# A change to a kernel

A Trainium2 kernel in raw Bass. Each change is traced through the code before it is run; then its result is given, and at the end why.

## The inputs

From the reference program:

~~~python
D_MODEL = 2048
BATCH = 1
SEQ = 512
DEPTH = 1
DEC_BATCH = 1
DEC_SEQ = 64
PAST_LEN = 128
CHUNK = 64
N_META = 16
HEAD_DIM = 64
MIX_WIDTH = D_MODEL
FOX_WIDTH = MIX_WIDTH // 2
SWA_WIDTH = MIX_WIDTH - FOX_WIDTH
N_FOX_HEADS = FOX_WIDTH // HEAD_DIM
N_SWA_HEADS = SWA_WIDTH // HEAD_DIM
N_SWA_KV = N_SWA_HEADS // 4
SWA_GROUP = N_SWA_HEADS // N_SWA_KV
SWA_KV_WIDTH = N_SWA_KV * HEAD_DIM
WINDOW = 128
WINDOW_CHUNKS = WINDOW // CHUNK
N_BUCKETS = 32
MAX_DISTANCE = 128
Q_BLOCK = 128
ALPHA = (2 * DEPTH) ** 0.25
BETA = (8 * DEPTH) ** -0.25
LN_EPS = 1e-5
NEG = -1e30
SCALE = HEAD_DIM ** -0.5
SPLIT_SIZES = (FOX_WIDTH, FOX_WIDTH, FOX_WIDTH, FOX_WIDTH, N_FOX_HEADS,
               SWA_WIDTH, SWA_KV_WIDTH, SWA_KV_WIDTH, SWA_WIDTH)
IN_COLS = sum(SPLIT_SIZES)
kernel_name = "hybrid_fox_swa_streaming_step"
_drawn_inputs = setup_inputs
def setup_inputs(seed: int = 0) -> dict:
    key = jax.random.key(seed)
    ks = jax.random.split(key, 16)
    swa_len = min(WINDOW, PAST_LEN)
    f32 = jnp.float32
    return {
        "x_prompt": jax.random.normal(ks[0], (BATCH, SEQ, D_MODEL), f32),
        "x_sample": jax.random.normal(ks[1], (DEC_BATCH, DEC_SEQ, D_MODEL), f32),
        "cache_fox_k": jax.random.normal(ks[2], (DEPTH, DEC_BATCH, PAST_LEN, N_FOX_HEADS, HEAD_DIM), f32),
        "cache_fox_v": jax.random.normal(ks[3], (DEPTH, DEC_BATCH, PAST_LEN, N_FOX_HEADS, HEAD_DIM), f32),
        "cache_fox_logf": jax.nn.log_sigmoid(2.0 + jax.random.normal(ks[4], (DEPTH, DEC_BATCH, PAST_LEN, N_FOX_HEADS), f32)),
        "cache_swa_k": jax.random.normal(ks[5], (DEPTH, DEC_BATCH, swa_len, N_SWA_KV, HEAD_DIM), f32),
        "cache_swa_v": jax.random.normal(ks[6], (DEPTH, DEC_BATCH, swa_len, N_SWA_KV, HEAD_DIM), f32),
        "meta_tokens": jax.random.normal(ks[7], (N_META, D_MODEL), f32),
        "w_in": jax.random.normal(ks[8], (DEPTH, D_MODEL, IN_COLS), f32) * D_MODEL ** -0.5,
        "b_forget": 2.0 + 0.5 * jax.random.normal(ks[9], (DEPTH, N_FOX_HEADS), f32),
        "swa_sinks": 0.5 * jax.random.normal(ks[10], (DEPTH, N_SWA_HEADS), f32),
        "rel_bias": 0.1 * jax.random.normal(ks[11], (N_BUCKETS, N_SWA_HEADS), f32),
        "w_out": jax.random.normal(ks[12], (DEPTH, MIX_WIDTH, D_MODEL), f32) * (MIX_WIDTH ** -0.5 * BETA),
        "ln_g": 1.0 + 0.05 * jax.random.normal(ks[13], (DEPTH, D_MODEL), f32),
        "ln_b": 0.02 * jax.random.normal(ks[14], (DEPTH, D_MODEL), f32),
    }
def setup_inputs(seed=0):
    import zlib
    import numpy as np
    out = dict(_drawn_inputs(seed))
    spreads = {}
    factors = {'cache_fox_k': 4.382,
     'cache_fox_v': 3.027,
     'cache_fox_logf': 8.0,
     'swa_sinks': 52.661,
     'rel_bias': 24.237,
     'ln_b': 2.793}
    for name, (base, spread) in spreads.items():
        noise = np.random.default_rng([zlib.crc32(name.encode()), seed]).standard_normal(out[name].shape)
        drawn = base * np.exp(spread * noise) if base else spread * noise
        out[name] = __import__('jax').numpy.asarray(drawn.astype(out[name].dtype))
    for name, factor in factors.items():
        out[name] = (out[name] * factor).astype(out[name].dtype)
    return out
~~~

## The kernel

This version passes the check below. Parts that the changes do not touch are left out, as marked.

~~~python
from contextlib import ExitStack
import numpy as np
import concourse.bass as bass
from concourse import mybir
F32 = mybir.dt.float32
F32R = mybir.dt.float32r
ALU = mybir.AluOpType
ACT = mybir.ActivationFunctionType
AX = mybir.AxisListType.X
P = 128
D_MODEL = 2048
SEQ, DEC_SEQ, PAST, N_META = 512, 64, 128, 16
HD, CHUNK = 64, 64
N_HEADS = 16
WINDOW = 128
N_BUCKETS, MAX_DISTANCE = 32, 128
SCALE = HD ** -0.5
# ... lines 18 to 20 left out
KO = D_MODEL // P
TOK = N_META + SEQ + DEC_SEQ
NQ = SEQ + DEC_SEQ
NEW = N_META + SEQ
C_LEN = NEW + PAST + DEC_SEQ
C_SAMPLE = NEW
FOX_PAIRS = SWA_PAIRS = N_HEADS // 2
PAIRS = FOX_PAIRS + SWA_PAIRS
KV_SETS = FOX_PAIRS + 2
PROJ_TILES = 4 * FOX_PAIRS + 2 * 2 + 2 * SWA_PAIRS
NT = D_MODEL // 512
OUT_TILES = 4 * NT
W_TILES = PROJ_TILES + OUT_TILES
W_LEN = KO * P
X_PARTS = 8
# ... lines 36 to 41 stand in the diff
UNITS = [(index, head) for index in range(5) for head in range(2)]
QTILE = [3, 2, 1, 0, 4]
V_NEW, V_CACHE = 5, 6
def t5_bucket(rel):
    half, exact = N_BUCKETS // 2, N_BUCKETS // 4
    n = abs(rel)
# ... lines 48 to 53 left out
def bias_runs():
    buckets = [t5_bucket(i - 255) for i in range(REL)]
    cuts = [0] + [i for i in range(1, REL) if buckets[i] != buckets[i - 1]] + [REL]
    return [(a, b, buckets[a]) for a, b in zip(cuts, cuts[1:])]
class Fox:
# ... lines 59 to 63 left out
    def first(u):
# ... lines 65 to 98 left out
class Stretch:
    def __init__(self, tiles, n0, own=None, pair=None, kv=None, kind=None, g=None, kvs=None,
                 turn_before=None, keep=False, first=False, final=False):
        self.tiles, self.n0, self.own, self.pair, self.kv = tiles, n0, own, pair, kv
        self.kind, self.g, self.kvs = kind, g, kvs
        self.turn_before, self.keep, self.first, self.final = turn_before, keep, first, final
# ... lines 105 to 111 left out
            score, turn, value = [[min(u + c, self.steps - 1) for u in range(10)] for c in (1, 4, 7)]
        self.score_at, self.turn_at, self.value_at = score, turn, value
        self.out_at = None if kind is None or keep else value[-1] + 2
        self.before_at = 0 if final else 2
# ... lines 116 to 126 stand in the diff
        return 6 if self.final else 4 + p % 2
    def value_bank(self, u):
        return 7 if self.final else 6 + u % 2
    def heads_bank(self, part):
        return (6 if self.final else 4) + part
def build(nc, xT, w_all, w_ff, b_f, lf_cache, k_cache, v_cache, sinks, rel, keep_k, keep_v,
          x_p, x_s, ln_g, ln_b, y_p, y_s, fkT, fvT, lf_out, skT, svT, kept_k, kept_v):
    ctx = ExitStack()
    with ctx:
        place = [(nc.sbuf_base + 63) // 64 * 64]
        def sb(name, shape, dt, at=None):
            size = int(np.prod(shape[1:])) * 4
            if at is None:
                at = place[0]
                place[0] += (size + 31) // 32 * 32
            return nc.alloc_sbuf_tensor_at(name, shape, dt, offset=at)
        def sem(name):
            return ctx.enter_context(nc.semaphore(name))
        xh = sb("xh", [P, KO, TOK], F32R)
        xl = sb("xl", [P, KO, TOK], F32R)
        w_raw_at = place[0]
        w_raw = [sb(f"w_raw{i}", [P, W_LEN], F32) for i in range(2)]
        wh = [sb(f"wh{i}", [P, W_LEN], F32R) for i in range(2)]
        wl = [sb(f"wl{i}", [P, W_LEN], F32R) for i in range(2)]
        stage_at = place[0]
        x_raw = sb("x_raw", [P, KO, TOK], F32)
        mixT = sb("mixT", [P, KO, TOK], F32, at=stage_at)
        rows = sb("rows", [P, MT, D_MODEL], F32, at=stage_at)
        attention_at = place[0] = stage_at + MT * D_MODEL * 4
        cqp = sb("cqp", [P, 5, 2], F32)
        kT = sb("kT", [P, TOK], F32)
        vT = sb("vT", [P, TOK], F32)
        qT = sb("qT", [P, NQ], F32)
        kc = sb("kc", [P, PAST], F32)
# ... lines 161 to 166 stand in the diff
        g_tmp = sb("g_tmp", [P, 2, NQ // 2], F32)
        cq = sb("cq", [P, 5, N_HEADS], F32)
        ident = sb("ident", [P, P], F32)
        causal = sb("causal", [P, P], F32)
        cT = sb("cT", [N_HEADS, C_LEN], F32)
        sink = sb("sink", [P, N_HEADS], F32)
        small = sb("small", [P, 64], F32)
        bf = sb("bf", [N_HEADS, 1], F32)
# ... lines 175 to 181 stand in the diff
        ones = cbc[0:16, 0, 0:TOK]
        lfT = kT[0:16, :]
        more_at, norm_at = attention_at, attention_at + 4 * 4 * W_LEN
        wh += [sb(f"wh{2 + i}", [P, W_LEN], F32R, at=more_at + 2 * i * 4 * W_LEN) for i in range(2)]
        wl += [sb(f"wl{2 + i}", [P, W_LEN], F32R, at=more_at + (2 * i + 1) * 4 * W_LEN) for i in range(2)]
# ... lines 187 to 190 left out
        gain = sb("gain", [P, D_MODEL], F32, at=w_raw_at)
        shift = sb("shift", [P, D_MODEL], F32, at=w_raw_at + 4 * W_LEN)
        ps = ctx.enter_context(nc.psum_tensor("ps", [P, 8, 512], F32))
        T_BANK, O_BANK = 4, 6
        c_rows = nc.dram_tensor("c_rows", [N_HEADS, C_LEN], F32, kind="Internal").ap()
# ... lines 196 to 207 stand in the diff
        bias_made, bias_stored, bias_copied = sem("bias_made"), sem("bias_stored"), sem("bias_copied")
        constants, ones_made = sem("constants"), sem("ones_made")
        row_terms_loaded = sem("row_terms_loaded")
        k_cached, v_cached = sem("k_cached"), sem("v_cached")
        k_stored, v_stored, kept_stored = sem("k_stored"), sem("v_stored"), sem("kept_stored")
        pair_terms = sem("pair_terms")
        silu_tanh = sem("silu_tanh")
        scored, score_read, masked, max_ready = sem("scored"), sem("score_read"), sem("masked"), sem("max_ready")
        max_raw, exp_done, sink_done, total_done, recip_done = (
            sem(n) for n in ("max_raw", "exp_done", "sink_done", "total_done", "recip_done"))
        turned, turned_read = sem("turned"), sem("turned_read")
        valued, value_read = sem("valued"), sem("value_read")
        heads_turned, gated = sem("heads_turned"), sem("gated")
# ... lines 221 to 229 left out
        def whole(engine, run):
# ... lines 231 to 233 left out
            for m in range(2):
                first, n0 = FOX_PAIRS + 4 * m, 4 * FOX_PAIRS + 10 * m
                run(Stretch("vgqk", n0, own=Swa, pair=first, kv=FOX_PAIRS + m, kind=Swa if m else Fox,
                            g=first - 1, kvs=FOX_PAIRS + m, turn_before=first - 2 if m else None, keep=True))
                with engine.Fori(first + 1, first + 4) as g:
                    run(Stretch("gq", 2 * g + (n0 + 2 - 2 * first), own=Swa, pair=g, kind=Swa, g=g - 1,
                                kvs=FOX_PAIRS + m + 1, turn_before=g - 2, keep=True))
            run(Stretch("", PROJ_TILES, kind=Swa, g=PAIRS - 1, kvs=KV_SETS, turn_before=PAIRS - 2, final=True))
        def span(kind_of_tile, h):
# ... lines 243 to 248 stand in the diff
                weights(PROJ_TILES + t + 1, (t + 1) % 2, r // 2, out_free(0, t + 1) if t else None)
        def out_free(nt, q, back=2):
            before, a = divmod(q - back, 4)
            return (out_summed, MT * (nt + before + 1)) if a == 3 else (out_tile_done, 3 * (nt + before) + a + 1)
# ... lines 253 to 256 left out
            return (MT + m) % 8
        def row_range(m):
            return slice(0, P) if m < 4 else slice(P - DEC_SEQ, P)
# ... lines 260 to 278 stand in the diff
                sp.dma_start(dst[:], src.partition_broadcast(P)).then_inc(norm_loaded, 16)
            for m in range(MT):
                for half in range(2):
                    c = slice(half * (D_MODEL // 2), (half + 1) * (D_MODEL // 2))
                    sp.wait_ge(normed, 2 * m + half + 1)
                    out = y_p[m * P:(m + 1) * P, c] if m < 4 else y_s[:, c]
                    sp.dma_start(out, rows[row_range(m), m, c]).then_inc(y_stored, 16)
# ... lines 286 to 294 stand in the diff
            nc.gpsimd.memset(causal[:], 0.0).then_inc(constants, 1)
            pool.wait_ge(constants, 2)
            nc.gpsimd.memset(bias[0:CHUNK, :, 3 * CHUNK:], NEG).then_inc(constants, 1)
            pool.wait_ge(constants, 3)
            nc.gpsimd.memset(bias[CHUNK:P, :, 0:CHUNK], NEG).then_inc(constants, 1)
            pool.wait_ge(constants, 4)
            nc.gpsimd.affine_select(out=ident[:], in_=ident[:], compare_op=ALU.not_equal, fill=1.0, base=0,
                                    pattern=[[-1, P]], channel_multiplier=1).then_inc(constants, 1)
            nc.gpsimd.affine_select(out=causal[:], in_=causal[:], compare_op=ALU.is_ge, fill=NEG, base=0,
                                    pattern=[[-1, P]], channel_multiplier=1).then_inc(constants, 1)
            pool.wait_ge(bias_made, 1)
            pool.dma_start(rel_rows, bias_rows).then_inc(bias_stored, 16)
            pool.wait_ge(c_ready, 3)
# ... lines 308 to 311 left out
            def load_bias(g):
                for i, (a, b, lo, hi) in enumerate(((0, CHUNK, 0, 3 * CHUNK), (CHUNK, P, CHUNK, 2 * P))):
                    base = rel_copies[bass.ds(2 * g - 2 * FOX_PAIRS, 2), a, P - 1 - a + lo:P - a + lo]
                    src = bass.AP(tensor=base.tensor, offset=base.offset,
# ... lines 316 to 361 left out
            for m in range(MT):
# ... lines 363 to 366 left out
                src = x_p[m * P:(m + 1) * P, :] if m < 4 else x_s
                pool.dma_start(rows[row_range(m), m, :], src).then_inc(rows_loaded, 16)
            for s, n in ((v_stored, KV_SETS), (k_stored, KV_SETS), (kept_stored, 2), (lf_stored, 1)):
                pool.wait_ge(s, 16 * n)
        @block.scalar
        def _(act):
# ... lines 373 to 379 stand in the diff
                nc.scalar.activation(wh[slot][:, a:a + W_LEN // 2], w_raw[raw][:, a:a + W_LEN // 2],
                                     ACT.Copy).then_inc(w_high, 1)
            def evacuate(st, k, h):
                tile, n = st.tiles[k], st.n0 + k
                act.wait_ge(projected[h], n + 1)
                first, width = span(tile, h)
                src = ps[:, st.bank(k, h), 0:width]
                if tile == "g":
                    nc.scalar.activation(g_tmp[:, h, :], src, ACT.Tanh, scale=0.5).then_inc(silu_tanh, 1)
                elif tile == "q":
                    nc.scalar.activation(qT[:, first - N_META:first - N_META + width], src, ACT.Copy,
                                         scale=SCALE).then_inc(evacuated[h], 1)
                else:
                    dst, stored = (kT, k_stored) if tile == "k" else (vT, v_stored)
                    if h == 0 and st.kind is not None:
                        act.wait_ge(stored, 16 * st.kv)
                    if h == 0 and st.first and tile == "k":
                        act.wait_ge(lf_stored, 16)
                    nc.scalar.activation(dst[:, first:first + width], src, ACT.Copy).then_inc(evacuated[h], 1)
            def probabilities(st, u):
                index, head = UNITS[u]
                tile, slot, n = QTILE[index], u % 5, 10 * st.g + u + 1
# ... lines 402 to 409 left out
            def keep_turned(st, u):
# ... lines 411 to 415 left out
                for i, piece in enumerate(st.kind.blocks(tile)):
                    p = st.kind.first(u) + i
                    act.wait_ge(turned, st.kind.base(st.g) + p + 1)
                    bank = st.turn_bank(p)
                    j = 0
                    while j < len(piece):
# ... lines 422 to 425 left out
                        src = ps[0:w, bank, j * P:k * P].rearrange("p (b q) -> p b q", q=P)[:, :, 0:q]
                        ins = nc.scalar.activation(pt[0:w, u % 2, b + j:b + k, 0:q], src, ACT.Copy)
                        j = k
                    ins.then_inc(turned_read, 1)
                    b += len(piece)
            def normalize(st, u):
                index, head = UNITS[u]
                slot, n = u % 5, 10 * st.g + u + 1
                q = P if QTILE[index] < 4 else DEC_SEQ
                act.wait_ge(valued, n)
# ... lines 436 to 448 stand in the diff
                    if r == 0 and 1 <= k <= len(st.tiles):
                        evacuate(st, k - 1, 1)
# ... lines 451 to 457 stand in the diff
                        keep_turned(st, u)
                    for u in st.at(st.value_at, s - 1):
                        normalize(st, u)
                    if st.final:
# ... lines 462 to 477 stand in the diff
            with act.Fori(1, NT - 1) as nt:
                for q in range(1, 5):
                    for half in range(2):
                        weights_high(PROJ_TILES + 4 * nt + q, q % 4, half, out_free(nt, q))
# ... lines 482 to 491 left out
        def _(dve):
            def weights_low(n, slot, half, free=None):
                dve.wait_ge(w_high, 2 * n + half + 1)
                a = slice(half * (W_LEN // 2), (half + 1) * (W_LEN // 2))
                nc.vector.tensor_tensor(wl[slot][:, a], w_raw[slot % 2][:, a], wh[slot][:, a].bitcast(F32),
                                        ALU.subtract).then_inc(w_low, 1)
            def silu(st, k, h):
                dve.wait_ge(silu_tanh, 2 * st.pair + h + 1)
                nc.vector.scalar_tensor_tensor(out=at_pair(st.pair, h * (NQ // 2), NQ // 2), in0=g_tmp[:, h, :],
                                               scalar=1.0, in1=ps[:, st.bank(k, h), 0:NQ // 2], op0=ALU.add,
                                               op1=ALU.mult).then_inc(evacuated[h], 1)
# ... lines 503 to 551 left out
            def reciprocals(st, u):
                slot, n = u % 5, 10 * st.g + u + 1
# ... lines 554 to 562 left out
                nc.vector.reciprocal(rc, t).then_inc(recip_done, 1)
            def gate_heads(st, g):
                for i, (first, width) in enumerate(((0, SEQ), (SEQ, DEC_SEQ))):
                    dve.wait_ge(heads_turned, 2 * g + i + 1)
                    m = at_pair(g, first, width)
                    nc.vector.scalar_tensor_tensor(out=m, in0=ps[:, st.heads_bank(i), 0:width], scalar=0.5, in1=m,
                                                   op0=ALU.mult, op1=ALU.mult).then_inc(gated, 1)
            def keep_values(st):
                for i, (rows_, b0, n, bank, j) in enumerate(((N_META, 0, 1, 0, 0), (P, 1, 3, 0, 1),
                                                           (P, 4, 1, 1, 0), (DEC_SEQ, 5, 1, 1, 1))):
                    dve.wait_ge(v_turned, 2 * st.kv + bank + 1)
# ... lines 574 to 579 stand in the diff
                                        ALU.subtract).then_inc(mix_low, 1)
            def run(st):
                if st.final:
# ... lines 583 to 589 stand in the diff
                    if r == 0 and 1 <= k <= len(st.tiles) and st.tiles[k - 1] == "g":
# ... lines 591 to 596 stand in the diff
                        reciprocals(st, u)
                    if st.turn_before is not None and s == st.before_at:
                        gate_heads(st, st.turn_before)
                    if s == st.out_at:
                        gate_heads(st, st.g)
                    if s == st.v_at:
                        keep_values(st)
                    if st.final:
# ... lines 605 to 658 stand in the diff
                return rows[row_range(m), m, bass.ds(nt * 512, 512)]
            def add_residual(nt, m, bank):
                dve.wait_ge(out_summed, MT * nt + m + 1)
                row = at_column_tile(m, nt)
                nc.vector.scalar_tensor_tensor(out=row, in0=row, scalar=ALPHA, in1=ps[row_range(m), bank, :],
                                               op0=ALU.mult, op1=ALU.add).then_inc(residual, 1)
# ... lines 665 to 686 left out
            for m in range(MT):
# ... lines 688 to 694 left out
                nc.vector.reciprocal(rstd[r, 1, m:m + 1], rstd[r, 0, m:m + 1]).then_inc(rstd_ready, 1)
                dve.wait_ge(norm_loaded, 32)
                halves = [slice(i * (D_MODEL // 2), (i + 1) * (D_MODEL // 2)) for i in range(2)]
                for c in halves:
                    nc.vector.scalar_tensor_tensor(out=rows[r, m, c], in0=rows[r, m, c], scalar=moments[r, m, 0:1],
                                                   in1=gain[r, c], op0=ALU.subtract,
                                                   op1=ALU.mult).then_inc(centred, 1)
                dve.wait_ge(rstd_ready, m + 1)
                for i, c in enumerate(halves):
                    dve.wait_ge(centred, 2 * m + i + 1)
                    nc.vector.scalar_tensor_tensor(out=rows[r, m, c], in0=rows[r, m, c], scalar=rstd[r, 1, m:m + 1],
                                                   in1=shift[r, c], op0=ALU.mult, op1=ALU.add).then_inc(normed, 1)
# ... lines 707 to 727 stand in the diff
                q = P if tile < 4 else DEC_SEQ
                if u == 0:
                    for h in range(2):
                        pe.wait_ge(evacuated[h], st.n0)
# ... lines 732 to 737 left out
                elif st.kind is Swa and tile:
                    first = N_META + P * (tile - 1)
# ... lines 740 to 742 left out
                for i, piece in enumerate(pieces):
# ... lines 744 to 748 left out
                    for key, at in piece:
                        ins = nc.tensor.matmul(ps[0:q, st.score_bank(p), at:at + key.shape[1]], query, key,
                                               start=True, stop=True)
                    ins.then_inc(scored, 1)
            def turn(st, u):
                index, head = UNITS[u]
# ... lines 755 to 797 left out
            def turn_values(st):
# ... lines 799 to 802 left out
                for bank, blocks in enumerate((((0, N_META), (N_META, P), (N_META + P, P), (N_META + 2 * P, P)),
                                               ((N_META + 3 * P, P), (NEW, DEC_SEQ)))):
                    for j, (first, w) in enumerate(blocks):
                        ins = nc.tensor.transpose(ps[0:w, T_BANK + bank, j * P:(j + 1) * P],
                                                  vT[:, first:first + w], ident[:])
                    ins.then_inc(v_turned, 1)
            def out_group(tile, slot, ko, m, bank):
# ... lines 810 to 812 left out
                for i, (a, b) in enumerate(((xh, wh), (xh, wl), (xl, wh))):
                    ins = nc.tensor.matmul(ps[:, bank, :], a[:, ko, q0:q0 + P], b[slot][:, w],
# ... lines 815 to 820 left out
            def out_step(s):
                for i in range(GROUPS * s, GROUPS * (s + 1)):
# ... lines 823 to 826 left out
                    if ko == 0:
                        if m < 2:
                            pe.wait_ge(evacuated[m], PROJ_TILES)
                        else:
                            pe.wait_ge(score_read if m < 4 else turned_read, Swa.base(PAIRS - 1))
                    ins = out_group(t, t % 2, ko, m, m)
                    if ko == KO - 1:
                        ins.then_inc(out_summed, 1)
# ... lines 835 to 841 stand in the diff
                    for u in st.at(st.turn_at, s):
                        turn(st, u)
                    for u in st.at(st.score_at, s):
                        score(st, u)
                    if st.turn_before is not None and s == st.before_at:
                        turn_heads(st, st.turn_before)
                    if s == st.out_at:
                        turn_heads(st, st.g)
                    if s == st.v_at:
# ... lines 851 to 875 stand in the diff
                    q = ko // 4
                    out_chunk_waits(4 * nt + q, ko)
                    for m in range(MT):
                        if ko == 0:
                            pe.wait_ge(residual, MT * (nt - 1) + m + 1)
                        ins = out_group(4 * nt + q, q, ko, m, m)
                        if ko == KO - 1:
                            ins.then_inc(out_summed, 1)
                        elif ko % 4 == 3 and m == MT - 1:
                            ins.then_inc(out_tile_done, 1)
            for m in range(MT):
                if last_bank(m) < MT:
                    pe.wait_ge(residual, MT * (NT - 2) + last_bank(m) + 1)
                for ko in range(KO):
                    if m == 0:
                        out_chunk_waits(4 * (NT - 1) + ko // 4, ko)
                    ins = out_group(4 * (NT - 1) + ko // 4, ko // 4, ko, m, last_bank(m))
# ... lines 893 to 898 left out
def kernel(x_prompt, x_sample, cache_fox_k, cache_fox_v, cache_fox_logf, cache_swa_k, cache_swa_v,
# ... lines 900 to 903 left out
    width = N_HEADS * HD
    kv_width = width // 4
    start = np.cumsum([0, width, width, width, width, N_HEADS, width, kv_width, kv_width])
    fq, fk, fv, fg, ff, sq, sk, sv, sg = start
# ... lines 908 to 925 left out
    w_all = np.concatenate([w_proj.reshape(PROJ_TILES, P, W_LEN), w_o.reshape(OUT_TILES, P, W_LEN)])
# ... lines 927 to 929 left out
    def cached_keys(c):
        return c.transpose(1, 2, 0).reshape(-1, P, PAST)
    def cached_values(c):
        return c.reshape(PAST, -1, P).transpose(1, 0, 2)
# ... lines 934 to 940 stand in the diff
        "v_cache": np.concatenate([cached_values(fv_c), cached_values(sv_c)]),
        "sinks": np.asarray(swa_sinks)[0][swa],
        "rel": np.asarray(rel_bias)[:, swa].T,
        "keep_k": sk_c[DEC_SEQ:].reshape(PAST - DEC_SEQ, kv_width),
        "keep_v": sv_c[DEC_SEQ:].reshape(PAST - DEC_SEQ, kv_width),
# ... lines 946 to 956 left out
    ins, args = {}, {}
    for name, a in arrays.items():
        ins[f"in_{name}"] = np.ascontiguousarray(a)
        args[name] = nc.dram_tensor(f"in_{name}", a.shape, F32, kind="ExternalInput").ap()
    for name, shape in outputs.items():
        args[name] = nc.dram_tensor(f"out_{name}", shape, F32, kind="ExternalOutput").ap()
# ... lines 963 to 979 left out
~~~

## The check

Each version is built for the chip and then run in the instruction-level simulator with its race detector on. The run must end, and the outputs must be finite and agree with the reference within bounds. A version can fail by a data race, a semaphore race, a deadlock, NaN or inf, wrong values, a read of memory that it has not written, or a refusal by the build. The simulator fills memory that was never written with NaN and refuses most reads of bytes that still belong to an earlier tile.

## Change 1, to the kernel above

~~~diff
--- before.py
+++ after.py
@@ -36,6 +36,7 @@
 MT = 5
 REL = 384
 STEPS = 8
+GATES_AT = (2 * STEPS + 1, 2 * STEPS + 4, 2 * STEPS + 6, 3 * STEPS + 4)
 GROUPS = 4
 OUT_STEPS = KO * MT // GROUPS
 TILE_STEPS = OUT_STEPS // 4
@@ -116,11 +117,12 @@
         self.v_at = None
         if "v" in tiles:
             self.v_at = value[-1] + 3 if kind else 20
+        self.begin = 2 * STEPS if first else 0
         self.end = max(self.steps, (self.out_at or 0) + 1)
     def at(self, plan, s):
         return [u for u in range(10) if self.kind and plan[u] == s]
     def bank(self, k, h):
-        return h
+        return 2 + h if self.first and k == 1 else h
     def score_bank(self, p):
         return 5 if self.final else 2 + p % 2
     def turn_bank(self, p):
@@ -161,6 +163,7 @@
         v_nat = sb("v_nat", [P, 7, P], F32)
         tb = sb("tb", [P, 5, TOK], F32)
         pt = sb("pt", [P, 2, 5, P], F32)
+        cbc_at = place[0]
         cbc = sb("cbc", [P, 2, C_LEN], F32)
         bias = sb("bias", [P, 2, 2 * P], F32)
         o_nat = sb("o_nat", [P, 5, P], F32)
@@ -175,7 +178,8 @@
         assert place[0] <= nc.sbuf_usable_end, place[0]
         neg_max, total, recip = small[:, 0:5], small[:, 8:13], small[:, 16:21]
         sink_exp, sink_pair, neg_sink = small[:, 24:29], small[:, 32:34], small[:, 34:36]
-        wff = o_nat[:, 0:2, :].rearrange("p a b -> p (a b)")
+        wff_parts = sb("wff_parts", [P, KO, 3, N_HEADS], F32R, at=cbc_at + TOK * 4)
+        wff = o_nat[:, 0:2, :].rearrange("p a (b c) -> p (a b) c", c=N_HEADS)
         bias_rows, relT, lfc = pt[0:16, 0, 0:3, :], pt[0:16, 1, 0, 0:32], pt[0:16, 1, 1, :]
         bias_rows = bias_rows.rearrange("p a b -> p (a b)")
         z, e, u1, wk, az = (tb[0:16, i, :] for i in range(5))
@@ -196,12 +200,15 @@
         rel_rows = nc.dram_tensor("rel_rows", [N_HEADS, REL], F32, kind="Internal").ap()
         rel_copies = nc.dram_tensor("rel_copies", [N_HEADS, P, REL], F32, kind="Internal").ap()
         x_loaded = [sem(f"x_loaded{i}") for i in range(X_PARTS)]
-        small_loaded = sem("small_loaded")
+        wff_loaded, small_loaded = sem("wff_loaded"), sem("small_loaded")
+        wff_high, wff_low = sem("wff_high"), sem("wff_low")
+        w_half_loaded = [sem(f"w_half_loaded{i}") for i in range(4)]
         w_loaded = [sem("w_loaded0"), sem("w_loaded1")]
         x_high, x_low = sem("x_high"), sem("x_low")
         w_high, w_low = sem("w_high"), sem("w_low")
         projected = [sem("projected0"), sem("projected1")]
         evacuated = [sem("evacuated0"), sem("evacuated1")]
+        gates_joined = sem("gates_joined")
         gates_summed, gate_step, gate_exp = sem("gates_summed"), sem("gate_step"), sem("gate_exp")
         c_ready, c_stored, cq_turned, cq_ready = (sem(n) for n in ("c_ready", "c_stored", "cq_turned", "cq_ready"))
         lf_stored = sem("lf_stored")
@@ -243,6 +250,12 @@
             if kind_of_tile in "kv":
                 return h * (TOK // 2), TOK // 2
             return N_META + h * (NQ // 2), NQ // 2
+        opening = [("x", 0), ("w", 0), ("w", 1), ("x", 1), ("x", 2), ("x", 3), ("w", 2), ("w", 3)]
+        opening += [("x", i) for i in range(4, X_PARTS)]
+        def x_part(i):
+            return slice(i * KO // X_PARTS, (i + 1) * KO // X_PARTS)
+        def w_part(i):
+            return i % 2, slice(i // 2 * (W_LEN // 2), (i // 2 + 1) * (W_LEN // 2))
         def out_split(weights, s):
             t, r = divmod(s, TILE_STEPS)
             if r in (1, 3):
@@ -260,19 +273,27 @@
         block = ctx.enter_context(nc.Block())
         @block.sync
         def _(sp):
-            step = KO // X_PARTS
-            for i in range(X_PARTS):
-                sp.dma_start(x_raw[:, i * step:(i + 1) * step, :],
-                             xT[:, i * step:(i + 1) * step, :]).then_inc(x_loaded[i], 16)
-                if i == 3:
-                    sp.dma_start(w_raw[0][:], w_all[0]).then_inc(w_loaded[0], 16)
-            sp.dma_start(w_raw[1][:], w_all[1]).then_inc(w_loaded[1], 16)
-            with sp.Fori(1, W_TILES // 2) as j:
-                for i in range(2):
-                    sp.wait_ge(w_high, 4 * j + 2 * i - 2)
-                    sp.wait_ge(w_low, 4 * j + 2 * i - 2)
-                    sp.dma_start(w_raw[i][:], w_all[bass.ds(2 * j + i, 1)].rearrange("a p n -> p (a n)")
-                                 ).then_inc(w_loaded[i], 16)
+            sp.dma_start(wff, w_ff).then_inc(wff_loaded, 16)
+            for what, i in opening:
+                if what == "x":
+                    sp.dma_start(x_raw[:, x_part(i), :], xT[:, x_part(i), :]).then_inc(x_loaded[i], 16)
+                else:
+                    slot, a = w_part(i)
+                    sp.dma_start(w_raw[slot][:, a], w_all[slot, :, a]).then_inc(w_half_loaded[i], 16)
+                if what == "x" and i == 1:
+                    for dst, src in ((bf[:], b_f), (lfc, lf_cache), (relT, rel),
+                                     (sink[:], sinks.partition_broadcast(P))):
+                        sp.dma_start(dst, src).then_inc(small_loaded, 16)
+            def load_weights(n, slot, halves):
+                sp.wait_ge(w_high, halves)
+                sp.wait_ge(w_low, halves)
+                sp.dma_start(w_raw[slot][:], w_all[bass.ds(n, 1)].rearrange("a p n -> p (a n)")
+                             ).then_inc(w_loaded[slot], 16)
+            load_weights(2, 0, 3)
+            with sp.Fori(1, W_TILES // 2 - 1) as j:
+                load_weights(2 * j + 1, 1, 4 * j)
+                load_weights(2 * j + 2, 0, 4 * j + 2)
+            load_weights(W_TILES - 1, 1, 2 * W_TILES - 4)
             for i, (dst, src) in enumerate(((gain, ln_g), (shift, ln_b))):
                 sp.wait_ge(w_high, 2 * (W_TILES - 1 + i))
                 sp.wait_ge(w_low, 2 * (W_TILES - 1 + i))
@@ -286,9 +307,6 @@
             sp.wait_ge(y_stored, 2 * 16 * MT)
         @block.gpsimd
         def _(pool):
-            for dst, src in ((wff, w_ff), (bf[:], b_f), (lfc, lf_cache), (relT, rel),
-                             (sink[:], sinks.partition_broadcast(P))):
-                pool.dma_start(dst, src).then_inc(small_loaded, 16)
             pool.dma_start(kept_k, keep_k).then_inc(kept_stored, 16)
             pool.dma_start(kept_v, keep_v).then_inc(kept_stored, 16)
             nc.gpsimd.memset(ident[:], 0.0).then_inc(constants, 1)
@@ -373,7 +391,7 @@
             def weights_high(n, slot, half, free=None):
                 raw = slot % 2
                 if half == 0:
-                    act.wait_ge(w_loaded[raw], 8 * (n - raw) + 16)
+                    act.wait_ge(w_loaded[raw], 8 * (n - raw))
                     if free is not None:
                         act.wait_ge(*free)
                 a = half * (W_LEN // 2)
@@ -436,13 +454,45 @@
                 act.wait_ge(recip_done, n)
                 nc.scalar.activation(o_nat[0:q, index, HD * head:HD * head + HD], ps[0:q, st.value_bank(u), 0:HD],
                                      ACT.Copy, scale=recip[0:q, slot:slot + 1]).then_inc(value_read, 1)
+            def opening_splits(st):
+                act.wait_ge(wff_loaded, 16)
+                nc.scalar.activation(wff_parts[:, :, 0, :], wff, ACT.Copy).then_inc(wff_high, 1)
+                nc.scalar.activation(wff_parts[:, :, 1, :], wff, ACT.Copy).then_inc(wff_high, 1)
+                for what, i in opening:
+                    if what == "x":
+                        act.wait_ge(x_loaded[i], 16)
+                        nc.scalar.activation(xh[:, x_part(i), :], x_raw[:, x_part(i), :], ACT.Copy
+                                             ).then_inc(x_high, 1)
+                    else:
+                        slot, a = w_part(i)
+                        act.wait_ge(w_half_loaded[i], 16)
+                        nc.scalar.activation(wh[slot][:, a], w_raw[slot][:, a], ACT.Copy).then_inc(w_high, 1)
+                weights_high(2, 0, 0, (projected[1], 1))
+                evacuate(st, 0, 0)
+                evacuate(st, 0, 1)
+                weights_high(2, 0, 1)
+                evacuate(st, 1, 0)
+            def gates(s):
+                if s == GATES_AT[0]:
+                    act.wait_ge(gates_summed, 1)
+                    for h in range(2):
+                        half = slice(h * (TOK // 2), (h + 1) * (TOK // 2))
+                        ins = nc.scalar.activation(e[:, half], ps[32:48, O_BANK + h, 0:TOK // 2], ACT.Copy)
+                    ins.then_inc(gates_joined, 1)
+                    act.wait_ge(gate_step, 2)
+                    nc.scalar.activation(e, az, ACT.Exp, scale=-1.0).then_inc(gate_exp, 1)
+                elif s == GATES_AT[1]:
+                    act.wait_ge(gate_step, 3)
+                    nc.scalar.activation(az, u1, ACT.Ln).then_inc(gate_exp, 1)
             def mixed_high(ko):
                 act.wait_ge(gated, 2 * ko + 2)
                 nc.scalar.activation(xh[:, ko, 0:NQ], mixT[:, ko, 0:NQ], ACT.Copy).then_inc(mix_high, 1)
             def run(st):
                 if st.final:
                     mixed_high(0)
-                for s in range(st.end + 1):
+                if st.first:
+                    opening_splits(st)
+                for s in range(st.begin, st.end + 1):
                     k, r = divmod(s, STEPS)
                     if r == 4 and k < len(st.tiles):
                         evacuate(st, k, 0)
@@ -451,7 +501,9 @@
                     if k < len(st.tiles) and r in (1, 4):
                         n = st.n0 + k
                         weights_high(n + 1, (k + 1) % 2, r // 4,
-                                     None if st.first and k == 0 else (projected[1], n))
+                                     (projected[1], n))
+                    if st.first and s in GATES_AT:
+                        gates(s)
                     for u in st.at(st.score_at, s - 1):
                         probabilities(st, u)
                     for u in st.at(st.turn_at, s - 1):
@@ -462,16 +514,6 @@
                         out_split(weights_high, s)
                         for ko in mixed_at(s):
                             mixed_high(ko)
-            for i in range(X_PARTS):
-                part = slice(i * KO // X_PARTS, (i + 1) * KO // X_PARTS)
-                act.wait_ge(x_loaded[i], 16)
-                nc.scalar.activation(xh[:, part, :], x_raw[:, part, :], ACT.Copy).then_inc(x_high, 1)
-            for half in range(2):
-                weights_high(0, 0, half)
-            act.wait_ge(gate_step, 2)
-            nc.scalar.activation(e, az, ACT.Exp, scale=-1.0).then_inc(gate_exp, 1)
-            act.wait_ge(gate_step, 3)
-            nc.scalar.activation(az, u1, ACT.Ln).then_inc(gate_exp, 1)
             whole(act, run)
             act.wait_ge(k_stored, 16 * KV_SETS)
             act.wait_ge(v_stored, 16 * KV_SETS)
@@ -574,6 +616,75 @@
                     nc.vector.tensor_copy(v_nat[0:rows_, b0:b0 + n, :],
                                           ps[0:rows_, T_BANK + bank, j * P:(j + n) * P]
                                           .rearrange("p (b q) -> p b q", q=P)).then_inc(v_ready, 1)
+            def bias_table():
+                for a, b, bucket in bias_runs():
+                    ins = nc.vector.tensor_copy(bias_rows[:, a:b],
+                                                relT[:, bucket:bucket + 1].broadcast_to([16, b - a]))
+                ins.then_inc(bias_made, 1)
+            def opening_splits(st):
+                nc.vector.memset(ones, 1.0).then_inc(ones_made, 1)
+                dve.wait_ge(wff_high, 2)
+                nc.vector.tensor_tensor(wff_parts[:, :, 2, :], wff, wff_parts[:, :, 0, :].bitcast(F32),
+                                        ALU.subtract).then_inc(wff_low, 1)
+                for what, i in opening:
+                    if what == "x":
+                        dve.wait_ge(x_high, i + 1)
+                        nc.vector.tensor_tensor(xl[:, x_part(i), :], x_raw[:, x_part(i), :],
+                                                xh[:, x_part(i), :].bitcast(F32), ALU.subtract).then_inc(x_low, 1)
+                    else:
+                        slot, a = w_part(i)
+                        dve.wait_ge(w_high, i + 1)
+                        nc.vector.tensor_tensor(wl[slot][:, a], w_raw[slot][:, a], wh[slot][:, a].bitcast(F32),
+                                                ALU.subtract).then_inc(w_low, 1)
+                weights_low(2, 0, 0)
+                weights_low(2, 0, 1)
+                silu(st, 1, 0)
+            def gates(s):
+                if s == GATES_AT[0]:
+                    dve.wait_ge(gates_joined, 1)
+                    dve.wait_ge(small_loaded, 4 * 16)
+                    for h in range(2):
+                        half = slice(h * (TOK // 2), (h + 1) * (TOK // 2))
+                        ins = nc.vector.scalar_tensor_tensor(
+                            out=z[:, half], in0=ps[0:16, O_BANK + h, 0:TOK // 2], scalar=bf[:], in1=e[:, half],
+                            op0=ALU.add, op1=ALU.add)
+                    ins.then_inc(gate_step, 1)
+                    dve.wait_ge(gate_step, 1)
+                    nc.vector.scalar_tensor_tensor(out=az, in0=z, scalar=-1.0, in1=z, op0=ALU.mult,
+                                                   op1=ALU.max).then_inc(gate_step, 1)
+                    dve.wait_ge(gate_exp, 1)
+                    nc.vector.tensor_scalar(u1, e, 1.0, None, ALU.add).then_inc(gate_step, 1)
+                    dve.wait_ge(gate_step, 3)
+                    nc.vector.tensor_scalar(wk, u1, -1.0, 1e-30, ALU.add, ALU.max).then_inc(gate_step, 1)
+                    dve.wait_ge(gate_step, 4)
+                    nc.vector.reciprocal(wk, wk).then_inc(gate_step, 1)
+                elif s == GATES_AT[1]:
+                    dve.wait_ge(gate_step, 5)
+                    nc.vector.tensor_tensor(wk, wk, e, ALU.mult).then_inc(gate_step, 1)
+                    dve.wait_ge(gate_step, 6)
+                    dve.wait_ge(gate_exp, 2)
+                    nc.vector.tensor_tensor(wk, wk, az, ALU.mult).then_inc(gate_step, 1)
+                    dve.wait_ge(gate_step, 7)
+                    nc.vector.scalar_tensor_tensor(out=lfT, in0=z, scalar=0.0, in1=wk, op0=ALU.min,
+                                                   op1=ALU.subtract).then_inc(gate_step, 1)
+                    dve.wait_ge(gate_step, 8)
+                    dve.wait_ge(ones_made, 1)
+                    for i, (out, src, start) in enumerate((
+                            (cT[:, 0:NEW], lfT[:, 0:NEW], 0.0), (cT[:, NEW:NEW + PAST], lfc, 0.0),
+                            (cT[:, NEW + PAST:], lfT[:, NEW:], cT[:, NEW + PAST - 1:NEW + PAST]))):
+                        if i == 2:
+                            dve.wait_ge(c_ready, 2)
+                        n = out.shape[1]
+                        nc.vector.tensor_tensor_scan(out, ones[:, 0:n], src, start, ALU.mult,
+                                                     ALU.add).then_inc(c_ready, 1)
+                elif s == GATES_AT[2]:
+                    bias_table()
+                else:
+                    dve.wait_ge(cq_turned, 1)
+                    nc.vector.tensor_copy(cq[:, 0:4, :], ps[:, O_BANK, 0:64].rearrange("p (a b) -> p a b", b=16)
+                                          ).then_inc(cq_ready, 1)
+                    nc.vector.tensor_copy(cq[0:DEC_SEQ, 4, :], ps[0:DEC_SEQ, O_BANK, 64:80]).then_inc(cq_ready, 1)
+                    dve.wait_ge(cq_ready, 2)
             def mixed_low(ko):
                 dve.wait_ge(mix_high, ko + 1)
                 nc.vector.tensor_tensor(xl[:, ko, 0:NQ], mixT[:, ko, 0:NQ], xh[:, ko, 0:NQ].bitcast(F32),
@@ -583,7 +694,9 @@
                     mixed_low(0)
                 if st.kind:
                     pair_constants(st)
-                for s in range(st.end + 1):
+                if st.first:
+                    opening_splits(st)
+                for s in range(st.begin, st.end + 1):
                     k, r = divmod(s, STEPS)
                     if r == 4 and k < len(st.tiles) and st.tiles[k] == "g":
                         silu(st, k, 0)
@@ -591,6 +704,8 @@
                         silu(st, k - 1, 1)
                     if k < len(st.tiles) and r in (1, 4):
                         weights_low(st.n0 + k + 1, (k + 1) % 2, r // 4)
+                    if st.first and s in GATES_AT:
+                        gates(s)
                     for u in st.at(st.score_at, s):
                         scores(st, u)
                     for u in st.at(st.score_at, s - 2):
@@ -605,54 +720,6 @@
                         out_split(weights_low, s)
                         for ko in mixed_at(s):
                             mixed_low(ko)
-            dve.wait_ge(small_loaded, 5 * 16)
-            for a, b, bucket in bias_runs():
-                ins = nc.vector.tensor_copy(bias_rows[:, a:b], relT[:, bucket:bucket + 1].broadcast_to([16, b - a]))
-            ins.then_inc(bias_made, 1)
-            nc.vector.memset(ones, 1.0).then_inc(ones_made, 1)
-            for i in range(X_PARTS):
-                part = slice(i * KO // X_PARTS, (i + 1) * KO // X_PARTS)
-                dve.wait_ge(x_high, i + 1)
-                nc.vector.tensor_tensor(xl[:, part, :], x_raw[:, part, :], xh[:, part, :].bitcast(F32),
-                                        ALU.subtract).then_inc(x_low, 1)
-            for half in range(2):
-                weights_low(0, 0, half)
-            dve.wait_ge(gates_summed, 1)
-            for h in range(2):
-                half = slice(h * (TOK // 2), (h + 1) * (TOK // 2))
-                ins = nc.vector.tensor_scalar(z[:, half], ps[0:16, O_BANK + h, 0:TOK // 2], bf[:], None, ALU.add)
-            ins.then_inc(gate_step, 1)
-            dve.wait_ge(gate_step, 1)
-            nc.vector.scalar_tensor_tensor(out=az, in0=z, scalar=-1.0, in1=z, op0=ALU.mult,
-                                           op1=ALU.max).then_inc(gate_step, 1)
-            dve.wait_ge(gate_exp, 1)
-            nc.vector.tensor_scalar(u1, e, 1.0, None, ALU.add).then_inc(gate_step, 1)
-            dve.wait_ge(gate_step, 3)
-            nc.vector.tensor_scalar(wk, u1, -1.0, 1e-30, ALU.add, ALU.max).then_inc(gate_step, 1)
-            dve.wait_ge(gate_step, 4)
-            nc.vector.reciprocal(wk, wk).then_inc(gate_step, 1)
-            dve.wait_ge(gate_step, 5)
-            nc.vector.tensor_tensor(wk, wk, e, ALU.mult).then_inc(gate_step, 1)
-            dve.wait_ge(gate_step, 6)
-            dve.wait_ge(gate_exp, 2)
-            nc.vector.tensor_tensor(wk, wk, az, ALU.mult).then_inc(gate_step, 1)
-            dve.wait_ge(gate_step, 7)
-            nc.vector.scalar_tensor_tensor(out=lfT, in0=z, scalar=0.0, in1=wk, op0=ALU.min,
-                                           op1=ALU.subtract).then_inc(gate_step, 1)
-            dve.wait_ge(gate_step, 8)
-            dve.wait_ge(ones_made, 1)
-            for i, (out, src, start) in enumerate((
-                    (cT[:, 0:NEW], lfT[:, 0:NEW], 0.0), (cT[:, NEW:NEW + PAST], lfc, 0.0),
-                    (cT[:, NEW + PAST:], lfT[:, NEW:], cT[:, NEW + PAST - 1:NEW + PAST]))):
-                if i == 2:
-                    dve.wait_ge(c_ready, 2)
-                n = out.shape[1]
-                nc.vector.tensor_tensor_scan(out, ones[:, 0:n], src, start, ALU.mult, ALU.add).then_inc(c_ready, 1)
-            dve.wait_ge(cq_turned, 1)
-            nc.vector.tensor_copy(cq[:, 0:4, :], ps[:, O_BANK, 0:64].rearrange("p (a b) -> p a b", b=16)
-                                  ).then_inc(cq_ready, 1)
-            nc.vector.tensor_copy(cq[0:DEC_SEQ, 4, :], ps[0:DEC_SEQ, O_BANK, 64:80]).then_inc(cq_ready, 1)
-            dve.wait_ge(cq_ready, 2)
             whole(dve, run)
             nc.vector.memset(eps[:], LN_EPS).then_inc(eps_ready, 1)
             def at_column_tile(m, nt):
@@ -707,21 +774,53 @@
         @block.tensor
         def _(pe):
             def project(st, k, h, quarter):
-                n, slot = st.n0 + k, k % 2
-                first, width = span(st.tiles[k], h)
-                if quarter == 0 and not (st.first and k == 0):
-                    pe.wait_ge(evacuated[h], n)
+                n = st.n0 + k
+                if quarter == 0:
+                    pe.wait_ge(evacuated[h], 1 if st.first and k == 2 else n)
                 if h == 0 and quarter % 2 == 0:
                     pe.wait_ge(w_low, 2 * n + quarter // 2 + 1)
-                for ko in range(4 * quarter, 4 * quarter + 4):
-                    if st.first and k == 0 and h == 0 and ko % 2 == 0:
-                        pe.wait_ge(x_low, ko // 2 + 1)
+                products(st, k, h, range(4 * quarter, 4 * quarter + 4))
+            def products(st, k, h, chunks):
+                first, width = span(st.tiles[k], h)
+                for ko in chunks:
                     w = slice(ko * P, (ko + 1) * P)
                     for i, (a, b) in enumerate(((wh, xh), (wh, xl), (wl, xh))):
-                        ins = nc.tensor.matmul(ps[:, st.bank(k, h), 0:width], a[slot][:, w], b[:, ko, first:first + width],
+                        ins = nc.tensor.matmul(ps[:, st.bank(k, h), 0:width], a[k % 2][:, w],
+                                               b[:, ko, first:first + width],
                                                start=(ko == 0 and i == 0), stop=(ko == KO - 1 and i == 2))
-                if quarter == 3:
-                    ins.then_inc(projected[h], 1)
+                    if ko == KO - 1:
+                        ins.then_inc(projected[h], 1)
+            def opening_products(st):
+                pe.wait_ge(constants, 6)
+                pe.wait_ge(wff_low, 1)
+                for i in range(X_PARTS):
+                    pe.wait_ge(x_low, i + 1)
+                    chunks = range(x_part(i).start, x_part(i).stop)
+                    for ko in chunks:
+                        w = wff_parts[:, ko, :, :].rearrange("p a b -> p (a b)")
+                        for h in range(2):
+                            half = slice(h * (TOK // 2), (h + 1) * (TOK // 2))
+                            for x in (xh, xl):
+                                ins = nc.tensor.matmul(ps[0:48, O_BANK + h, 0:TOK // 2], w, x[:, ko, half],
+                                                       start=(ko == 0 and x is xh), stop=(ko == KO - 1 and x is xl))
+                    if i == X_PARTS - 1:
+                        ins.then_inc(gates_summed, 1)
+                    for k in range(2):
+                        if i % 4 == 0:
+                            pe.wait_ge(w_low, 2 * (i // 4) + k + 1)
+                        if k == 0 or i < X_PARTS - 2:
+                            for h in range(2):
+                                products(st, k, h, chunks)
+                for h in range(2):
+                    products(st, 1, h, range(x_part(X_PARTS - 2).start, KO))
+            def turn_gates():
+                pe.wait_ge(c_ready, 3)
+                for index in range(5):
+                    tile = QTILE[index]
+                    first, q = (N_META + P * tile, P) if tile < 4 else (NEW + PAST, DEC_SEQ)
+                    ins = nc.tensor.transpose(ps[0:q, O_BANK, 16 * index:16 * index + 16], cT[:, first:first + q],
+                                              ident[0:16, 0:16])
+                ins.then_inc(cq_turned, 1)
             def score(st, u):
                 index, head = UNITS[u]
                 tile, r = QTILE[index], slice(HD * head, HD * head + HD)
@@ -835,7 +934,9 @@
                     elif ko % 4 == 3 and m == MT - 1:
                         ins.then_inc(out_tile_done, 1)
             def run(st):
-                for s in range(st.end):
+                if st.first:
+                    opening_products(st)
+                for s in range(st.begin, st.end):
                     k, r = divmod(s, STEPS)
                     for u in st.at(st.value_at, s):
                         values(st, u)
@@ -851,25 +952,10 @@
                         turn_values(st)
                     if k < len(st.tiles):
                         project(st, k, r // 4, r % 4)
+                    if st.first and s == GATES_AT[3]:
+                        turn_gates()
                     if st.final:
                         out_step(s)
-            pe.wait_ge(small_loaded, 5 * 16)
-            for ko in range(KO):
-                if ko % (KO // X_PARTS) == 0:
-                    pe.wait_ge(x_loaded[ko * X_PARTS // KO], 16)
-                for h in range(2):
-                    ins = nc.tensor.matmul(ps[0:16, O_BANK + h, 0:TOK // 2], wff[:, ko * 16:(ko + 1) * 16],
-                                           x_raw[:, ko, h * (TOK // 2):(h + 1) * (TOK // 2)],
-                                           start=(ko == 0), stop=(ko == KO - 1))
-            ins.then_inc(gates_summed, 1)
-            pe.wait_ge(c_ready, 3)
-            pe.wait_ge(constants, 6)
-            for index in range(5):
-                tile = QTILE[index]
-                first, q = (N_META + P * tile, P) if tile < 4 else (NEW + PAST, DEC_SEQ)
-                ins = nc.tensor.transpose(ps[0:q, O_BANK, 16 * index:16 * index + 16], cT[:, first:first + q],
-                                          ident[0:16, 0:16])
-            ins.then_inc(cq_turned, 1)
             whole(pe, run)
             with pe.Fori(1, NT - 1) as nt:
                 for ko in range(KO):
@@ -934,7 +1020,7 @@
     arrays = {
         "xT": x.T.reshape(KO, P, TOK).transpose(1, 0, 2),
         "w_all": w_all,
-        "w_ff": w[:, ff:ff + N_HEADS].reshape(KO, P, N_HEADS).transpose(1, 0, 2).reshape(P, KO * N_HEADS),
+        "w_ff": w[:, ff:ff + N_HEADS].reshape(KO, P, N_HEADS).transpose(1, 0, 2),
         "b_f": np.asarray(b_forget).reshape(N_HEADS, 1),
         "lf_cache": np.asarray(cache_fox_logf)[0, 0].T,
         "k_cache": np.concatenate([cached_keys(fk_c), cached_keys(sk_c)]),
~~~

### Trace

1. The diff, hunk by hunk:
 - `GATES_AT` = (17, 20, 22, 28).
 - `Stretch.begin` is 16 for the first stretch. Its k=1 tile uses banks 2 and 3.
 - `wff_parts` is laid in `cbc`, and `wff` becomes a 3-D view of `o_nat`.
 - New semaphores: `wff_loaded`, `wff_high`, `wff_low`, `w_half_loaded`, `gates_joined`. An `opening` list is added.
 - SP interleaves x parts and weight halves, takes over the small loads and has a new weight schedule. Pool loses the small loads.
 - ACT: `w_loaded` waits lose 16, and `opening_splits` and `gates` are added.
 - DVE: the same two, plus `bias_table`; the old prologue goes.
 - PE: `project` is split, with `opening_products` and `turn_gates` added; the prologue goes.
 - Host: `w_ff` stays [P, 16, 16].

2. Space. `C_LEN` = 528+128+64 = 720, so `cbc` has 5760 bytes per partition. `ones` takes bytes 0 to 2368. `wff_parts` takes 16*3*16*4 = 3072 bytes, 2368 to 5440, so it stays inside and beside `ones`. `place[0]` does not move. `wff` covers 256 floats, and strides 128 and 16 merge into one step of 16.

3. Can a later `cbc` load overwrite `wff_parts` under PE? Pool passes `pool.wait_ge(c_ready, 3)` before its later loads. `c_ready` follows `gate_step`, `gates_joined`, then `gates_summed`, which sits on the last gate matmul. Matmuls complete in program order, so the reads are over.

4. SP weights. `W_TILES` = 52+16 = 68.
 - Tile 2 into slot 0 waits for 3: w0, w1 and w2 split, where `w_part` puts w0 and w2 in slot 0.
 - j=1: tile 3 waits for 4 (w3 done), and tile 4 waits for 6 (tile 2's two halves).
 - j=32, the last: tile 65 waits for 128 = 2*63+2, and tile 66 for 130.
 - Tile 67 waits for 132 = 2*65+2.
 - The gain load waits for 134, the end of tile 66.
 Every tile is loaded once.

5. Loaded counts. `8 * (n - raw)` gives 16 for n=2 and for n=3, each the first DMA on its semaphore, and 32 for n=4. No semaphore has two of these loads in flight, because the later load waits for splits that followed the earlier one. The four small loads share one semaphore, but DVE waits for all 64.

6. Opening order. Weight halves appear as 0, 1, 2, 3 and x parts as 0..7, so `i + 1` matches each counter on DVE. PE at i=0 waits for `x_low` 1, then `w_low` 1 (slot 0, first half) and 2 (slot 1). Parts 0..3 are chunks 0..7, the first half. At i=4 the waits are 3 and 4, the second halves. For k=1, parts 6 and 7 are deferred and done as `range(12, 16)`. Each chunk is therefore multiplied once, with start at chunk 0 and stop at chunk 15.

7. Accumulation groups. Gates use banks 6 and 7, k=0 uses banks 0 and 1, k=1 uses 2 and 3. Each open group has its own bank, so a start cannot clear another's bits (the Trainium skill's "PSUM — Partial Sum Buffer" page makes the region bank by quadrant).

8. Gate arithmetic. The 48 columns are high, high, low. Rows 0:16 hold high*(xh+xl), and rows 32:48 hold low*(xh+xl). ACT copies the latter from partition 32 into `e`. DVE adds the PSUM rows, `bf` and `e`. There is one PSUM tensor and one SBUF tensor, both on partition 0. The sum is the full split product, and the middle 16 columns are padding.

9. Does `e` get overwritten too early? Exp waits for `gate_step` 2. Step 1 is on the last `z` write, which has read `e`. ACT and DVE are FIFO. Ln overwrites `az` after `gate_step` 3, which DVE gives after its wait for Exp's `gate_exp` 1. `wk` waits for steps 5, 6 and 7, and the third scan waits for `c_ready` 2.

10. Deadlock in the opening? ACT's `weights_high(2, 0, 0, (projected[1], 1))` needs PE's k=0 end, which needs `x_low` 8 and `w_low` 4. DVE reaches those from ACT's opening loop alone. DVE then waits for `w_high` 5 and 6, which ACT gives before `evacuate(st, 1, 0)`. The tanh releases `silu(st, 1, 0)`. The wait for `projected[1]` also covers h=0's reads of slot 0, since h=1 is issued after it.

11. First stretch from s=16. `silu(st, 1, ...)` shows tile 1 is a gate; the stretch's construction is left out. PE's k=2, h=0 waits for `evacuated[0]` 1, the evacuation of bank 0, and h=1 at s=20 likewise for bank 1. Could the gate's increment meet that wait instead? The silu follows a tanh queued behind ACT's evacuation, so the increments are ordered. At s=24 the wait is for 3: k=0, the gate and k=2. ACT at s=16 takes `evacuate(st, 1, 1)`, and at s=17 waits for `projected[1]` 2 before refilling slot 1.

12. `mixT` lies on `x_raw`. The silu writes it after DVE's subtractions and after ACT's copies, ordered by `silu_tanh`. PE no longer reads `x_raw`. `x_raw` ends at 37888 bytes, below `attention_at` at 40960.

13. Gates inside the loop. At s=17 ACT runs `weights_high(3, 1, 0)` before `gates`, and DVE's `weights_low` needs only that. DVE gives steps 1 and 2, ACT Exp, DVE steps 3 to 5. At s=20 ACT needs only step 3, already given. DVE then gives `c_ready` 3. At s=22 it gives `bias_made`, on which pool waits before `c_ready`. `evacuate` of a k tile waits for `lf_stored`; even at s=20 this holds up no DVE step up to 22, whose ACT needs are the half issued at s=20 and Ln, so these need closer order.

14. Correcting that last clause: if the k tile were k=2, ACT would block on `lf_stored` at s=20 before its half and Ln, and DVE could not reach `c_ready`. The printed Swa stretch orders "vgqk", but the first stretch's string is hidden. `evacuate(st, 0, ...)` followed by a gate matches "vg", and the 20 in `self.v_at = ... else 20` leaves the rest open. With "vgqk" the k tile is evacuated at s=28, after s=22, and closes. The hidden string leaves a small risk.

15. s=28. PE's `turn_gates` waits for `c_ready` 3 and writes bank 6, whose ACT and DVE readers finished before `c_ready`. DVE then copies `cq` after `cq_turned`. `turn_values` uses banks 4 and 5.

16. Removed waits. PE's `small_loaded` and `x_loaded` waits go with its reads of `x_raw`. `constants` 6 is now waited for at PE's start, and pool reaches it with no outside wait. `bias_table` reads `relT` after DVE's 64. Whether reuse of `pt` waits for `bias_stored` lies in left-out lines, whose waits do not change.

17. Weighing. No printed line gives a fault. The riskiest new access is `wff_parts` inside `cbc`, closed by `pool.wait_ge(c_ready, 3)`. The early overwrite of bank 0 is closed by `evacuated` 1. The remaining risk is the hidden tile order and the hidden `pt` reuse. The forecast is that the version passes.

Verdict before the run: it passes the check (chance of passing: 83 in 100).

### Result

The version passed the check.

## Why change 1 passed

A near version failed with a data race:

~~~text
RaceCondition: Single-core race (core 0)
READ(ident_73) without proper synchronization with prior op WRITE(ident_73) which is Pool instruction #12, but this READ is only synchronized with Pool instructions through #4.
Prior Instruction I-185 :  PL TensorScalarAffineSelect out=[dt.float32@ident_73_set:[[128, 128], [1, 128]]] in=[R[Pool_val_1065353216_186], dt.float32@ident_73_set:[[128, 128], [1, 128]]] base=0 pattern=[[-1, 128]] channel_multiplier=1 compare_op=AluOpType.not_equal fill_value=nan  update:S[constants]++1
[cut]
~~~

From that version to this one:

~~~diff
--- before.py
+++ after.py
@@ -792,4 +792,5 @@
                         ins.then_inc(projected[h], 1)
             def opening_products(st):
+                pe.wait_ge(constants, 6)
                 pe.wait_ge(wff_low, 1)
                 for i in range(X_PARTS):
@@ -815,5 +816,4 @@
             def turn_gates():
                 pe.wait_ge(c_ready, 3)
-                pe.wait_ge(constants, 6)
                 for index in range(5):
                     tile = QTILE[index]
~~~

The easiest place to break was PE's first read of `ident`. The old prologue waited `pe.wait_ge(constants, 6)` before `whole(pe, run)`, so every later transpose was covered. The change moves the gate transposes into the loop, at `GATES_AT[3]` = 28, while `turn_values(st)` runs at `st.v_at`, which is 20 for a stretch with "v" in its tiles and no kind. That transpose reads `ident[:]`.

The near version kept the wait inside `turn_gates`, so the transposes at step 20 came before it. Its message says a READ of `ident_73` was not ordered after the Pool `affine_select` that writes it, "only synchronized with Pool instructions through #4", while that write is #12. The printed part of the message does not name the reader. `turn_values` is the likely one, since `turn_gates` has the wait before its own transposes.

In this version `pe.wait_ge(constants, 6)` stands first in `opening_products`, ahead of all PE work. Pool's increments are ordered up to 4 by its own waits, and the last two are the `affine_select` calls, so 6 means both are complete. Pool needs nothing from PE to reach it, so the wait cannot deadlock. The rule, that a read of another engine's output needs a wait on its completion, comes from the message and from the Trainium skill's overview.

On a chip. No chip run of this version is shown, and a pass in the simulator leaves that open.

The trace in hindsight. The forecast was right. Step 16 saw that "`constants` 6 is now waited for at PE's start", which is the line that matters, but it did not say that `turn_values` reads `ident` at step 20, before `turn_gates` at 28. Step 17 named `wff_parts` inside `cbc` as the riskiest access instead.

Step 10: "from ACT's opening loop alone" is false. DVE also waits `wff_high` 2, which ACT gives before that loop.

Step 16: "`small_loaded` and `x_loaded` waits go with its reads of `x_raw`" is false for `small_loaded`. It covered `wff`, and `wff_low` now orders PE's reads of `wff_parts`.

Step 13's clause was corrected by step 14. Steps 11 and 14 inferred the first stretch's tile order from left-out lines. The pass settles, for the simulator, that order and the `pt` reuse.

To carry over. When a prologue block moves into a later step of an engine's loop, list every other reader on that engine that relied on the block's waits, and check whether one now runs before the moved wait, as the `ident` transposes at step 20 do before step 28.
